# A change to a kernel

A Trainium2 kernel in raw Bass. Each change is traced through the code before it is run; then its result is given, and at the end why.

## The inputs

From the reference program:

~~~python
D_MODEL = 1024
BATCH = 1
SEQ = 1024
DEPTH = 2
D_CONV = 512
CONV_WIDTH = 31
N_HEADS = 8
D_HEAD_OUT = 64
D_ATTN = N_HEADS * D_HEAD_OUT
D_MIX = D_CONV + D_ATTN
Q_LORA = 256
KV_LORA = 128
N_IDX_HEADS = 8
D_IDX = 64
TOPK_MAX = 256
N_BUCKETS = 32
MAX_DISTANCE = 128
Q_BLOCK = 128
EPS = 1e-6
SPLIT_SIZES = (D_CONV, D_CONV, D_CONV, Q_LORA, KV_LORA, D_IDX, N_IDX_HEADS, D_ATTN)
D_IN_PROJ = sum(SPLIT_SIZES)
DEPTH_2 = 1
D_RG = D_MODEL
RG_BLOCK_W = 256
RG_BLOCKS = D_RG // RG_BLOCK_W
CONV_W = 4
RG_C = 8.0
HG_EXPAND = 128
HG_HEADS = D_MODEL // HG_EXPAND
HG_DK = HG_EXPAND
HG_DV = D_MODEL // HG_HEADS
HG_CHUNK = 32
F_MIN = 1e-30
D_FF = 4 * D_MODEL
NORM_EPS = 1e-6
SPLIT_SIZES_2 = (D_RG, D_RG, HG_HEADS * HG_DK, HG_HEADS * HG_DK, HG_HEADS * HG_DV, HG_HEADS * HG_DV, D_MODEL, D_MODEL)
D_IN = sum(SPLIT_SIZES_2)
SPLIT_POINTS = tuple(np.cumsum(SPLIT_SIZES_2)[:-1].tolist())
_drawn_inputs = setup_inputs
def setup_inputs(seed=0):
    out = dict(first_inputs(seed))
    for name, value in second_inputs(seed + 1).items():
        if name != "x":
            out[name + "_2"] = value
    return out
def setup_inputs(seed=0):
    import zlib
    import numpy as np
    out = dict(_drawn_inputs(seed))
    spreads = {}
    factors = {'conv_b': 2.841,
     'conv_ln_b': 3.891,
     'q_norm_g': 3.692,
     'norm_mix_2': 3.859,
     'b_r_2': 55.567,
     'b_i_2': 28.669,
     'hg_norm_2': 23.253,
     'norm_mlp_2': 12.406,
     'norm_final_2': 7.409,
     'conv_b_2': 5.228}
    for name, (base, spread) in spreads.items():
        noise = np.random.default_rng([zlib.crc32(name.encode()), seed]).standard_normal(out[name].shape)
        drawn = base * np.exp(spread * noise) if base else spread * noise
        out[name] = __import__('jax').numpy.asarray(drawn.astype(out[name].dtype))
    for name, factor in factors.items():
        out[name] = (out[name] * factor).astype(out[name].dtype)
    return out
~~~

## The kernel

This version passes the check below. Parts that the changes do not touch are left out, as marked.

~~~python
from contextlib import ExitStack
import concourse.bass as bass
import concourse.mybir as mybir
import numpy as np
F32, BF16, I32 = mybir.dt.float32, mybir.dt.bfloat16, mybir.dt.int32
ALU, ACT, AX = mybir.AluOpType, mybir.ActivationFunctionType, mybir.AxisListType
P = 128
T = 1024
NT = T // P
D = 1024
KT = D // P
LAYERS = 2
# ... lines 13 to 15 left out
EPS = 1e-6
NEG = -3.0e38
# ... lines 18 to 24 stand in the diff
CHUNKS += [(2, f"o{j}") for j in range(4)]
MLP = [("up", 0)] + [c for j in range(1, 16) for c in (("up", j), ("dn", j - 1))] + [("dn", 15)]
CHUNKS += [(2, f"{c}{j}") for c, j in MLP]
CHUNK_AT = {c: n for n, c in enumerate(CHUNKS)}
# ... lines 29 to 40 left out
    big = 16 + (np.log(nf / np.float32(16)) / np.float32(np.log(8.0)) * np.float32(16)).astype(np.int32)
# ... lines 42 to 57 left out
def build(nc, ap, events):
    ctx = ExitStack()
    with ctx:
# ... lines 61 to 63 left out
        s_act_setup = ctx.enter_context(nc.semaphore("act_setup"))
# ... lines 65 to 70 left out
        s_conv_act = ctx.enter_context(nc.semaphore("conv_act"))
        s_conv_dve = ctx.enter_context(nc.semaphore("conv_dve"))
        s_diag = ctx.enter_context(nc.semaphore("diag"))
        s_dve_setup = ctx.enter_context(nc.semaphore("dve_setup"))
        s_dve_step = ctx.enter_context(nc.semaphore("dve_step"))
        s_fin = ctx.enter_context(nc.semaphore("fin"))
        s_g_in = [ctx.enter_context(nc.semaphore(f"g_in{i}")) for i in range(2)]
        s_g_out = [ctx.enter_context(nc.semaphore(f"g_out{i}")) for i in range(4)]
        s_gemm = ctx.enter_context(nc.semaphore("gemm"))
        s_gp_in = ctx.enter_context(nc.semaphore("gp_in"))
        s_gr_in = [ctx.enter_context(nc.semaphore(f"gr_in{i}")) for i in range(2)]
        s_hf = ctx.enter_context(nc.semaphore("hf"))
        s_hgrn = ctx.enter_context(nc.semaphore("hgrn"))
        s_hgrn_act = ctx.enter_context(nc.semaphore("hgrn_act"))
        s_hgrn_dve = ctx.enter_context(nc.semaphore("hgrn_dve"))
        s_hot_in = ctx.enter_context(nc.semaphore("hot_in"))
        s_ht_hi = ctx.enter_context(nc.semaphore("ht_hi"))
        s_ht_lo = ctx.enter_context(nc.semaphore("ht_lo"))
        s_latent_act = ctx.enter_context(nc.semaphore("latent_act"))
        s_latent_dve = ctx.enter_context(nc.semaphore("latent_dve"))
        s_lmax = ctx.enter_context(nc.semaphore("lmax"))
# ... lines 92 to 94 left out
        s_ot_lo = ctx.enter_context(nc.semaphore("ot_lo"))
# ... lines 96 to 98 left out
        s_pt_lo = ctx.enter_context(nc.semaphore("pt_lo"))
        s_qt_hi = ctx.enter_context(nc.semaphore("qt_hi"))
        s_qt_lo = ctx.enter_context(nc.semaphore("qt_lo"))
        s_r2 = ctx.enter_context(nc.semaphore("r2"))
        s_read_act = ctx.enter_context(nc.semaphore("read_act"))
        s_relb_in = ctx.enter_context(nc.semaphore("relb_in"))
        s_relu = ctx.enter_context(nc.semaphore("relu"))
# ... lines 106 to 110 left out
        s_sq = ctx.enter_context(nc.semaphore("sq"))
        s_rb_out = ctx.enter_context(nc.semaphore("rb_out"))
        s_toep_in = ctx.enter_context(nc.semaphore("toep_in"))
        s_turn = ctx.enter_context(nc.semaphore("turn"))
# ... lines 115 to 117 left out
        s_w_split = ctx.enter_context(nc.semaphore("w_split"))
        s_weigh = ctx.enter_context(nc.semaphore("weigh"))
        s_x_in = [ctx.enter_context(nc.semaphore(f"x_in{i}")) for i in range(8)]
        s_x_old = [ctx.enter_context(nc.semaphore(f"x_old{i}")) for i in range(2)]
        s_x_out = [ctx.enter_context(nc.semaphore(f"x_out{i}")) for i in range(2)]
        s_x_sum = ctx.enter_context(nc.semaphore("x_sum"))
# ... lines 124 to 134 stand in the diff
        def mark(sem, *what, by=1):
            counts[sem.name] = counts.get(sem.name, 0) + by
            assert (sem.name, *what) not in seen, (sem.name, what)
            seen[(sem.name, *what)] = counts[sem.name]
            return by
        def also(sem, *what):
            seen[(sem.name, *what)] = counts[sem.name]
        def when(sem, *what):
            return events[(sem.name, *what)] if events else 1
# ... lines 144 to 156 left out
        ht_hi = sb("ht_hi", [P, KT, T], BF16)
        ht_lo = sb("ht_lo", [P, KT, T], BF16)
        AR = (nc.sbuf_usable_end - nc.sbuf_base) // 4 - 32
        arena = sb("arena", [P, AR])
# ... lines 161 to 168 left out
        def bf(at, n):
            return fl(at, n // 2).bitcast(BF16)
        def psum(name, shape):
            return ctx.enter_context(nc.psum_tensor(name, shape, F32))
        big = [psum("big0", [P, 1024]), psum("big1", [P, 1024])]
# ... lines 174 to 179 left out
        def take(pe, pool, *what):
            n = turns.get(pool, 0) % len(pools[pool])
            turns[pool] = turns.get(pool, 0) + 1
            before = last_use.get((pool, n))
            if before and events:
                sem, value = events[("read", *before)]
                pe.wait_ge(sems[sem], value)
            last_use[(pool, n)] = what
            slot[what] = n
            return pools[pool][n]
        def freed(sem, *what):
            seen[("read", *what)] = (sem.name, counts[sem.name])
        def tile(pool, *what):
            return pools[pool][slot[what]]
        def mm3(pe, out, a, b, start, stop):
            (ah, al), (bh, bl) = a, b
            pe.matmul(out, ah, bh, start=start, stop=False)
            pe.matmul(out, ah, bl, start=False, stop=False)
            return pe.matmul(out, al, bh, start=False, stop=stop)
        def chunk(l, name, kt):
            n = CHUNK_AT[(l, name)] % RING
            return [w[:, n, :].rearrange("p (k c) -> p k c", k=kt) for w in (w_hi, w_lo)]
        def v_(name, i, n=1):
            return vec[:, VEC[name] + i:VEC[name] + i + n]
        hT = (ht_hi, ht_lo)
        AP_ = ap
        DIAG = [diag[:, 0, :], diag[:, 1, :]]
        TP = T + TAPS - 1
        X_TOK = fl(0, 8192).rearrange("p (t d) -> p t d", t=NT)
        A_CONV = fl(0, 4 * TP).rearrange("p (c t) -> p c t", c=4)
        ACC = fl(4 * TP, 4096).rearrange("p (c t) -> p c t", c=4)
        at = 4 * TP + 4096
# ... lines 212 to 225 left out
        PB = [fl(at, 1024), fl(at + 1024, 1024)]
# ... lines 227 to 231 left out
        RBC = fl(at, 1024)
        at += 1024
        HF = [fl(at, 512), fl(at + 512, 512)]
        at += 1024
        OT = [[bf(at, 128), bf(at + 64, 128)], [bf(at + 128, 128), bf(at + 192, 128)]]
# ... lines 237 to 246 stand in the diff
        GB = [fl(at - 256 - 1024 - 1024 - 2048 - 4224 - 4096 + 1024 * i, 1024) for i in range(4)]
        cb = RBC.rearrange("p (k m) -> p k m", k=KT)
        GPR = HFW
        GLD = [HFW, RBC]
        def mask_of(tb):
            return causal[:, P:2 * P] if tb == 0 else causal[:, :] if tb == 1 else score[tb]
        def s_(at, n=1):
            return small[:, at:at + n]
# ... lines 255 to 261 stand in the diff
        at = 8192 + 2054
        XC = [fl(at + 1024 * c, 1024) for c in range(2)]
        XS = [bf(at + 2048, 2048).rearrange("p (k t) -> p k t", k=2), bf(at + 3072, 2048).rearrange("p (k t) -> p k t", k=2)]
# ... lines 265 to 285 left out
        FINISH = (10, 11)
        hsteps = [(c, st) for c in range(2) for st in ["diag"] + list(range(7)) + ["tr", "ds", "o", "ss"]]
# ... lines 288 to 294 stand in the diff
        @block.sync
        def _(sp):
# ... lines 297 to 310 left out
            for i in range(NT):
# ... lines 312 to 319 left out
                if i == 4:
                    sp.wait_ge(s_rb_out, when(s_rb_out))
                    sp.dma_start(TOEP, bass.AP(AP_["rb"].tensor, 0, [[1, P], [384, NH], [1, 2 * P]])).then_inc(s_toep_in, mark(s_toep_in, by=16))
            for n in range(RING):
                weights(n)
            for l in range(LAYERS):
# ... lines 326 to 334 stand in the diff
                            sp.wait_ge(s_conv_dve, when(s_conv_dve, "yc_lo", 0, 3))
                            sp.dma_start(GPR, AP_["g_post"][0:1, :].partition_broadcast(P)).then_inc(s_gp_in, mark(s_gp_in, 0, by=16))
                        ada(i)
                    sp.wait_ge(s_dve_setup, when(s_dve_setup, "gate_row", 0))
                    sp.dma_start(GPR, AP_["g_post"][1:2, :].partition_broadcast(P)).then_inc(s_gp_in, mark(s_gp_in, 1, by=16))
# ... lines 340 to 382 left out
        def _(pe):
            def gemm_f(l, name, ct, key, rhs=hT, kts=KT, cols=None, pool="big", cw=256, N=T):
                w = chunk(l, name, CH // cw)
                g = take(pe, pool, *key)
                c0 = ct * P if cols is None else cols[0]
                m = P if cols is None else cols[1] - cols[0]
                for half in range(N // 512):
                    for k in range(kts):
                        ins = mm3(pe, g[0:m, half * 512:(half + 1) * 512], [x[:, k, c0:c0 + m] for x in w],
                                  [x[:, k, half * 512:(half + 1) * 512] for x in rhs], k == 0, k == kts - 1)
                ins.then_inc(s_gemm, mark(s_gemm, *key))
            def chunk_used(l, name, sem):
                seen[("used", CHUNK_AT[(l, name)])] = (sem.name, counts[sem.name])
# ... lines 396 to 417 left out
            def transpose_x(l):
                for half in range(2):
                    for j in range(4):
                        pe.wait_ge(s_xn, when(s_xn, l, half * 4 + j))
                    for kp in range(4):
                        g = take(pe, "big", "hx", l, half, kp)
                        for kk in range(2):
                            for j in range(4):
                                k = 2 * kp + kk
# ... lines 427 to 432 stand in the diff
                    for j, s in enumerate(srcs):
                        ins = pe.matmul(g[:, half * 512:(half + 1) * 512], ones, s[:, half * 512:(half + 1) * 512],
                                        start=j == 0, stop=j == len(srcs) - 1)
                ins.then_inc(s_gemm, mark(s_gemm, *key))
            def out_proj(l, yT):
                for c in range(4):
                    pe.wait_ge(s_w_split, when(s_w_split, CHUNK_AT[(l, f"o{c}")]))
                    w = chunk(l, f"o{c}", KT)
                    for tp in range(4):
                        g = take(pe, "big", "y", l, c, tp)
                        for j in range(2):
                            t0 = (2 * tp + j) * P
                            for k in range(KT):
                                ins = mm3(pe, g[:, j * 512:j * 512 + 256], [x[:, k, t0:t0 + P] for x in yT],
                                          [x[:, k, :] for x in w], k == 0, k == KT - 1)
                        ins.then_inc(s_gemm, mark(s_gemm, "y", l, c, tp))
                    chunk_used(l, f"o{c}", s_gemm)
# ... lines 450 to 456 left out
            for l in range(LAYERS):
# ... lines 458 to 464 left out
                pe.wait_ge(s_w_split, when(s_w_split, CHUNK_AT[(l, "cq")]))
                gemm_f(l, "cq", 0, ("cq", l, 0))
                gemm_f(l, "cq", 1, ("cq", l, 1))
                chunk_used(l, "cq", s_gemm)
                pe.wait_ge(s_w_split, when(s_w_split, CHUNK_AT[(l, "kvk")]))
# ... lines 470 to 482 stand in the diff
                ones_sum(("kvs", l), [HFW])
                pe.wait_ge(s_w_split, when(s_w_split, CHUNK_AT[(l, "qi")]))
                w = chunk(l, "qi", 1)
                g = take(pe, "t", "wi", l)
# ... lines 487 to 512 left out
                for tb in range(2, NT):
                    N = (tb + 1) * P
                    for h in range(NH):
                        g = take(pe, "big", "s", l, tb, h)
                        r0 = (h % 2) * 64
                        for c0 in range(0, N, 512):
                            c1 = min(N, c0 + 512)
# ... lines 520 to 525 stand in the diff
                    gemm_f(l, "pw2", n, ("pw2", l, n), rhs=LN_T, kts=4, cw=512)
                chunk_used(l, "pw2", s_gemm)
                if l == 0:
                    pe.wait_ge(s_dve_setup, when(s_dve_setup, "cb"))
# ... lines 530 to 535 stand in the diff
                pe.wait_ge(s_latent_dve, when(s_latent_dve, "kvtok_lo", l))
                steps = [(tb, h) for tb in range(NT) for h in range(NH)]
                def queries(tb):
                    g = take(pe, "big", "qt", l, tb)
# ... lines 540 to 544 left out
                def logits(tb, h):
                    N = (tb + 1) * P
# ... lines 547 to 580 left out
                for i in range(n + 5):
# ... lines 582 to 590 left out
                        values(*steps[i - 5], g)
                    if 1 <= i <= n:
# ... lines 593 to 601 stand in the diff
                for c in ("xa", "f", "q"):
                    pe.wait_ge(s_w_split, when(s_w_split, CHUNK_AT[(2, f"{c}{b}")]))
                    gemm_f(2, f"{c}{b}", 0, (c, b, 0))
                    gemm_f(2, f"{c}{b}", 1, (c, b, 1))
# ... lines 606 to 608 left out
                for tp in range(4):
                    g = take(pe, "big", "v", b, tp)
                    for j in range(2):
                        t0 = (2 * tp + j) * P
# ... lines 613 to 617 left out
                def hgrn(c, st):
                    key = (b, c, st)
                    v = VT[:, :, c * P:(c + 1) * P]
                    if st == "diag":
                        pe.wait_ge(s_read_act, when(s_read_act, "q", b, c))
                        pe.wait_ge(s_hgrn_dve, when(s_hgrn_dve, "kf0", b, c))
                        for half in range(2):
                            g = take(pe, "t", "hs", *key, half)
                            for s in range(4):
                                t0 = (half * 4 + s) * P
                                ins = pe.matmul(g[:, s * P:(s + 1) * P], KF[c][:, t0:t0 + P], QE[c][:, t0:t0 + P], start=True, stop=True)
                            ins.then_inc(s_hgrn, mark(s_hgrn, *key, half))
                    elif st == "tr":
                        pe.wait_ge(s_hgrn_dve, when(s_hgrn_dve, "lvl", b, c, 6))
                        for half in range(2):
                            g = take(pe, "t", "hs", *key, half)
                            for s in range(4):
                                t0 = (half * 4 + s) * P
# ... lines 636 to 711 left out
        def _(act):
            def tok_norm(l, i, src, col_ssq, col_rstd, name):
                act.activation(HFW, src, ACT.Square, accum_out=s_(col_ssq + i)).then_inc(s_sq, mark(s_sq, name, l, i))
                act.wait_ge(s_sq, when(s_sq, name, l, i))
                act.activation(s_(col_rstd + i), s_(col_ssq + i), ACT.Sqrt, scale=1.0 / D, bias=s_(S_EPS)).then_inc(s_rms, mark(s_rms, name, l, i))
# ... lines 717 to 729 left out
            for l in range(LAYERS):
# ... lines 731 to 742 left out
                    act.activation(A_CONV[:, ct, TAPS - 1:TP], tile("big", "uv", l, ct)[:, :], ACT.Copy).then_inc(s_read_act, mark(s_read_act, "uv", l, ct))
                    freed(s_read_act, "uv", l, ct)
                    act.wait_ge(s_gemm, when(s_gemm, "ug", l, ct))
                    act.activation(ACC[:, ct, :], tile("big", "ug", l, ct)[:, :], ACT.Sigmoid).then_inc(s_read_act, mark(s_read_act, "ug", l, ct))
# ... lines 747 to 751 left out
                    g = tile("big", "cq", l, k)
# ... lines 753 to 758 left out
                act.activation(RAW, tile("big", "kv", l)[:, :], ACT.Copy).then_inc(s_latent_act, mark(s_latent_act, "kv_raw", l))
                act.activation(HFW, tile("big", "kv", l)[:, :], ACT.Square).then_inc(s_latent_act, mark(s_latent_act, "kv_sq", l))
                freed(s_latent_act, "kv", l)
                act.wait_ge(s_gemm, when(s_gemm, "ki", l))
                act.activation(RB, tile("big", "ki", l)[:, :], ACT.Copy).then_inc(s_latent_act, mark(s_latent_act, "ki_raw", l))
                act.activation(KID[0], tile("big", "ki", l)[:, :], ACT.Copy).then_inc(s_latent_act, mark(s_latent_act, "ki_hi", l))
                freed(s_latent_act, "ki", l)
                if l == 0:
                    act.wait_ge(s_ada_used, when(s_ada_used, 31))
# ... lines 768 to 781 stand in the diff
                freed(s_latent_act, "cqs", l)
                act.wait_ge(s_gemm, when(s_gemm, "kvs", l))
                act.activation(SQ[:, 0:T], tile("big", "kvs", l)[:, :], ACT.Sqrt, scale=1.0 / 128, bias=s_(S_EPS)).then_inc(s_latent_act, mark(s_latent_act, "kv_rms", l))
                freed(s_latent_act, "kvs", l)
                for k in range(2):
                    act.wait_ge(s_latent_dve, when(s_latent_dve, "cq_n", l, k))
                    act.activation(CQ[0][:, k, :], CQ_RAW[:, k, :], ACT.Copy).then_inc(s_latent_act, mark(s_latent_act, "cq_hi", l, k))
                act.wait_ge(s_latent_dve, when(s_latent_dve, "kv_n", l))
                act.activation(KVT[0], RAW, ACT.Copy).then_inc(s_latent_act, mark(s_latent_act, "kvt_hi", l))
                act.wait_ge(s_gemm, when(s_gemm, "kvtok", l))
                act.activation(KVK[0], tile("big", "kvtok", l)[:, :].rearrange("p (s c) -> p s c", s=NT), ACT.Copy).then_inc(s_latent_act, mark(s_latent_act, "kvtok_hi", l))
# ... lines 793 to 799 stand in the diff
                    act.activation(A_CONV_SQ[:, c, :], ACC[:, c, :], ACT.Square).then_inc(s_conv_act, mark(s_conv_act, "ln_sq", l, c))
                also(s_conv_act, "ln_sq", l)
                act.wait_ge(s_gemm, when(s_gemm, "var", l))
                act.activation(RBC, tile("big", "var", l)[:, :], ACT.Sqrt, scale=1.0 / DC, bias=s_(S_EPS)).then_inc(s_conv_act, mark(s_conv_act, "ln_rms", l))
# ... lines 804 to 812 left out
                for i, (tb, h) in enumerate(steps):
                    N = (tb + 1) * P
                    act.wait_ge(s_gemm, when(s_gemm, "s", l, tb, h))
                    if i >= 2:
# ... lines 817 to 826 stand in the diff
                    act.activation(ht_hi[:, n, :], GLD[n % 2], ACT.Copy).then_inc(s_conv_act, mark(s_conv_act, "yc_hi", l, n))
# ... lines 828 to 833 stand in the diff
                def queries(tb):
                    act.wait_ge(s_gemm, when(s_gemm, "qt", l, tb))
                    if tb >= 2:
                        act.wait_ge(s_gemm, when(s_gemm, "lg", l, tb - 2, NH - 1))
                    act.activation(QT[tb % 2][0], tile("big", "qt", l, tb)[:, :].rearrange("p (h t) -> p h t", h=NH), ACT.Copy,
                                   scale=float(P) ** (-0.5)).then_inc(s_qt_hi, mark(s_qt_hi, l, tb))
                queries(0)
                for i in range(n + 7):
                    if i < n and steps[i][1] == 0:
# ... lines 843 to 848 stand in the diff
                        for q0 in range(0, tb + 1, 4):
                            m = min(tb + 1, q0 + 4) - q0
                            act.wait_ge(s_turn, when(s_turn, "pt", l, tb, h, q0))
# ... lines 852 to 860 left out
                    if i < n:
                        tb, h = steps[i]
                        N = (tb + 1) * P
                        act.wait_ge(s_nmx, when(s_nmx, l, tb, h))
                        act.activation(PB[h % 2][:, 0:N], PB[h % 2][:, 0:N], ACT.Exp, bias=s_(S_NMX + h % 2), accum_out=s_(S_SUM + h % 2)).then_inc(s_prob, mark(s_prob, l, tb, h))
                        if h == 3 and tb < NT - 1:
                            queries(tb + 1)
                    if i >= 7 and steps[i - 7][1] % 2 == 1:
# ... lines 869 to 888 stand in the diff
                        act.wait_ge(s_hf, when(s_hf, l, half, k))
                        act.activation(ht_hi[:, k, half * 512:(half + 1) * 512], HF[k % 2], ACT.Copy).then_inc(s_ht_hi, mark(s_ht_hi, l, half, k))
            def evac(out, func, *key, **kw):
                act.wait_ge(s_gemm, when(s_gemm, *key))
                act.activation(out, tile("big", *key)[:, :], func, **kw).then_inc(s_read_act, mark(s_read_act, *key))
# ... lines 894 to 912 left out
                    g = tile("big", "f", b, c)
# ... lines 914 to 926 left out
                    act.activation(VT[:, 2 * tp:2 * tp + 2, :], tile("big", "v", b, tp)[:, :].rearrange("p (j c) -> p j c", j=2)[:, :, 0:256], ACT.Copy).then_inc(s_hgrn_act, mark(s_hgrn_act, "v_in", b, tp))
# ... lines 928 to 1017 left out
        def _(dve):
            steps_ = [0]
            def step(ins):
                steps_[0] += 1
                ins.then_inc(s_dve_step, 1)
                dve.wait_ge(s_dve_step, steps_[0])
# ... lines 1024 to 1030 left out
                step(dve.tensor_reduce(s_(S_T, 16), tile("big", "ada", l)[:, 0:128].rearrange("p (n k) -> p n k", k=8), AX.X, ALU.add))
# ... lines 1032 to 1040 left out
                step(dve.tensor_tensor(gate_row[:, l, :], gate_row[:, l, :], tile("big", "gate", l)[:, :], ALU.add))
# ... lines 1042 to 1053 left out
                        g = tile("big", "hx", l, half, kp)
# ... lines 1055 to 1071 left out
            for l in range(LAYERS):
# ... lines 1073 to 1106 left out
                freed(s_latent_dve, "wi", l)
                dve.wait_ge(s_latent_act, when(s_latent_act, "kvtok_hi", l))
                dve.tensor_tensor(KVK[1], tile("big", "kvtok", l)[:, :].rearrange("p (s c) -> p s c", s=NT), KVK[0], ALU.subtract).then_inc(s_latent_dve, mark(s_latent_dve, "kvtok_lo", l))
                freed(s_latent_dve, "kvtok", l)
# ... lines 1111 to 1117 stand in the diff
                for c in range(4):
                    dve.scalar_tensor_tensor(ACC[:, c, :], tile("big", "mean", l)[:, :], -1.0 / DC, ACC[:, c, :], ALU.mult, ALU.add).then_inc(s_conv_dve, mark(s_conv_dve, "ln_c", l, c))
                freed(s_conv_dve, "mean", l)
                dve.wait_ge(s_conv_act, when(s_conv_act, "ln_rms", l))
# ... lines 1122 to 1125 left out
                    dve.tensor_tensor(ACC[:, c, :], ACC[:, c, :], RBC, ALU.mult).then_inc(s_conv_dve, mark(s_conv_dve, "ln_z", l, c))
# ... lines 1127 to 1132 left out
                for i, (tb, h) in enumerate(steps):
                    N = (tb + 1) * P
                    w = s_(S_W + tb * 8 + h)
                    dve.wait_ge(s_relu, when(s_relu, l, i))
                    if h == 0:
# ... lines 1138 to 1140 left out
                        dve.tensor_scalar(score[tb], PB[i % 2][:, 0:N], w, None, ALU.mult).then_inc(s_acc, mark(s_acc, l, i))
                        dve.wait_ge(s_acc, when(s_acc, l, i))
                        step(dve.tensor_tensor(score[tb][:, N - P:N], score[tb][:, N - P:N], causal[:, P:2 * P], ALU.add))
                    else:
# ... lines 1145 to 1183 stand in the diff
                    count(lambda j: fbits[:, j:j + 1].bitcast(F32))
                    step(dve.tensor_scalar(hit, cnt, TOPK - 0.5, None, ALU.is_ge))
# ... lines 1186 to 1189 left out
                for j, tb in enumerate(TBS):
                    N = (tb + 1) * P
                    thr = fbits[:, j:j + 1].bitcast(F32)
                    eq, run = PB[0][:, 0:N], PB[1][:, 0:N]
                    step(dve.tensor_scalar(eq, score[tb], thr, None, ALU.is_equal))
                    step(dve.tensor_tensor_scan(run, eq, eq, 0.0, ALU.add, ALU.max))
# ... lines 1196 to 1201 stand in the diff
                    dve.wait_ge(s_qt_hi, when(s_qt_hi, l, tb))
                    dve.scalar_tensor_tensor(QT[tb % 2][1], tile("big", "qt", l, tb)[:, :].rearrange("p (h t) -> p h t", h=NH), float(P) ** (-0.5),
                                             QT[tb % 2][0], ALU.mult, ALU.subtract).then_inc(s_qt_lo, mark(s_qt_lo, l, tb))
                    freed(s_qt_lo, "qt", l, tb)
                queries(0)
                for i in range(n + 8):
# ... lines 1208 to 1212 left out
                    if i < n:
                        tb, h = steps[i]
                        N = (tb + 1) * P
# ... lines 1216 to 1218 left out
                        dve.tensor_tensor_reduce(PB[h % 2][:, 0:N], tile("big", "lg", l, tb, h)[:, 0:N], mask_of(tb), 1.0, NEG, ALU.add, ALU.max,
                                                 s_(S_NMX + h % 2)).then_inc(s_lmax, mark(s_lmax, l, tb, h))
# ... lines 1221 to 1238 left out
                    if 6 <= i < n + 6:
# ... lines 1240 to 1243 left out
                        if i >= 10 and h % 2 == 0:
                            before = steps[i - 10]
                            dve.wait_ge(s_ya_lo, when(s_ya_lo, l, before[0], before[1] // 2))
                        dve.tensor_tensor(YF[r0:r0 + 64, h // 2 % 2, :], tile("o", "o", l, i - 1)[r0:r0 + 64, P:2 * P], GR[tb % 2][r0:r0 + 64, h // 2, :], ALU.mult).then_inc(s_ya, mark(s_ya, l, tb, h))
                        freed(s_ya, "o", l, i - 1)
                    if 8 <= i and steps[i - 8][1] % 2 == 1:
# ... lines 1250 to 1261 stand in the diff
            dve.tensor_tensor(LB, v_("lb", 0, 8), v_("lb", 0, 8), ALU.subtract).then_inc(s_dve_setup, mark(s_dve_setup, "lb_d"))
            dve.wait_ge(s_act_setup, when(s_act_setup, "lam_exp"))
            step(dve.tensor_scalar(Z2, E_, 2.0, None, ALU.add))
# ... lines 1265 to 1413 left out
                    dve.tensor_tensor(x, x, tile("big", "y", 2, c, tp)[:, :].rearrange("p (j c) -> p j c", j=2)[:, :, 0:256], ALU.add).then_inc(s_x_y, mark(s_x_y, c, tp))
# ... lines 1415 to 1434 left out
                        dve.tensor_tensor(XR[:, t, :], XR[:, t, :], tile("big", "dn", j, t)[:, :], ALU.add).then_inc(s_x_sum, mark(s_x_sum, j, t))
# ... lines 1436 to 1445 left out
def pack(inputs):
    f = {k: np.asarray(v) for k, v in inputs.items()}
    w = np.zeros((len(CHUNKS), P, CH), np.float32)
    def put(l, name, *parts):
        at = 0
        for a in parts:
            a = a.reshape(-1, P, a.shape[-1]).transpose(1, 0, 2)
            k = a.shape[1]
            w[CHUNK_AT[(l, name)]].reshape(P, k, -1)[:, :, at:at + a.shape[2]] = a
            at += a.shape[2]
    for l in range(LAYERS):
        wi = f["w_in"][l]
# ... lines 1458 to 1464 stand in the diff
        q[:, 0:1024] = f["w_qidx"][l].reshape(2, P, 512).transpose(1, 0, 2).reshape(P, 1024)
        q[:, 1024:1088] = wi[:, 1984:1992].reshape(KT, P, 8).transpose(1, 0, 2).reshape(P, 64)
        put(l, "uq", f["w_uq"][l])
        w[CHUNK_AT[(l, "uv")]][:, 0:512] = f["w_uv"][l].transpose(1, 0, 2).reshape(P, 512)
# ... lines 1469 to 1485 left out
def pack_2(f, put, w):
    wi = f["w_in_2"][0]
    at = {c: i * D for i, c in enumerate(["xa", "ga", "q", "f", "v", "gg", "ma", "mb"])}
# ... lines 1489 to 1497 left out
def kernel(**inputs):
# ... lines 1499 to 1502 left out
    for _ in range(2):
# ... lines 1504 to 1508 left out
        ap["gs"] = nc.dram_tensor("gs", (8, P, T), F32, kind="Internal").ap()
# ... lines 1510 to 1512 left out
~~~

## The check

Each version is built for the chip and then run in the instruction-level simulator with its race detector on. The run must end, and the outputs must be finite and agree with the reference within bounds. A version can fail by a data race, a semaphore race, a deadlock, NaN or inf, wrong values, a read of memory that it has not written, or a refusal by the build. The simulator fills memory that was never written with NaN and refuses most reads of bytes that still belong to an earlier tile.

## Change 1, to the kernel above

~~~diff
--- before.py
+++ after.py
@@ -18,7 +18,8 @@
 CH = 2048
 RING = 3
 DC = 512
-L_CHUNKS = ["u0", "u1", "u2", "u3", "cq", "kvk", "g0", "g1", "g2", "g3", "qi", "uq", "uv", "pw2", "o0", "o1", "o2", "o3"]
+L_CHUNKS = ["u0", "u1", "u2", "u3", "cq", "kvk", "g0", "g1", "qi", "g2", "g3", "pw2", "oc0", "oc1",
+            "uq", "uv", "oa0", "oa1"]
 B_CHUNKS = ["xa", "f", "q", "v", "ri", "ga", "ma", "gg", "mb"]
 CHUNKS = [(l, c) for l in range(LAYERS) for c in L_CHUNKS]
 CHUNKS += [(2, f"{c}{b}") for b in range(4) for c in B_CHUNKS]
@@ -124,11 +125,13 @@
         s_x_y = ctx.enter_context(nc.semaphore("x_y"))
         s_xn = ctx.enter_context(nc.semaphore("xn"))
         s_xnew = ctx.enter_context(nc.semaphore("xnew"))
+        s_y_half = ctx.enter_context(nc.semaphore("y_half"))
+        s_chosen = ctx.enter_context(nc.semaphore("chosen"))
         s_y_tok = ctx.enter_context(nc.semaphore("y_tok"))
         s_ya = ctx.enter_context(nc.semaphore("ya"))
         s_ya_hi = ctx.enter_context(nc.semaphore("ya_hi"))
         s_ya_lo = ctx.enter_context(nc.semaphore("ya_lo"))
-        readers = (s_act_setup, s_conv_act, s_conv_dve, s_dve_setup, s_dve_step, s_gemm, s_hf, s_hgrn_act, s_hgrn_dve, s_latent_act, s_latent_dve, s_lmax, s_ot_lo, s_pt_lo, s_qt_lo, s_read_act, s_relu, s_weigh, s_x_sum, s_x_y, s_y_tok, s_ya)
+        readers = (s_act_setup, s_conv_act, s_conv_dve, s_dve_setup, s_dve_step, s_gemm, s_hf, s_hgrn_act, s_hgrn_dve, s_latent_act, s_latent_dve, s_lmax, s_ot_lo, s_pt_lo, s_qt_lo, s_read_act, s_relu, s_weigh, s_x_sum, s_x_y, s_y_half, s_y_tok, s_ya)
         sems = {s.name: s for s in readers}
         counts = {}
         seen = {}
@@ -237,10 +240,12 @@
         at += 256
         B1_END = at
         assert B1_END <= tail
+        TBS = range(2, NT)
         sc_at = [0, 0]
         for tb in range(2, NT):
             sc_at.append(sc_at[-1] + (0 if tb == 2 else tb * P))
         score = [None, None] + [SC[:, sc_at[tb]:sc_at[tb] + (tb + 1) * P] for tb in range(2, NT)]
+        is_over = [None, None] + [bf(at - 256 - 1024 - 1024 - 2048 + sc_at[tb] // 2, (tb + 1) * P) for tb in TBS]
         HFW = fl(at - 256 - 1024, 1024)
         A_CONV_SQ = fl(0, 4096).rearrange("p (c t) -> p c t", c=4)
         LN_T = [bf(4 * TP, 4096).rearrange("p (c t) -> p c t", c=4), bf(4 * TP + 2048, 4096).rearrange("p (c t) -> p c t", c=4)]
@@ -255,7 +260,6 @@
         S_SSQ, S_RSTD, S_SSQ2, S_RSTD2, S_GS, S_W, S_NMX, S_SUM, S_RIN = 0, 8, 16, 24, 32, 96, 160, 162, 164
         S_CNT, S_KEEP, S_T, S_C, S_EPS = 168, 176, 184, 240, 248
         GSL = [s_(S_GS + 16 * i, 16) for i in range(4)]
-        TBS = range(2, NT)
         Y2 = [bf(0, 8192).rearrange("p (k t) -> p k t", k=KT), bf(4096, 8192).rearrange("p (k t) -> p k t", k=KT)]
         XAP = fl(8192, 2054).rearrange("p (c t) -> p c t", c=2)
         R_ = [fl(8192, 1024), fl(8192 + 1027, 1024)]
@@ -288,7 +292,6 @@
         ADA_PIECES = [(0, n, k) for n in range(4) for k in range(KT)] + [(0, n, k) for n in (4, 5) for k in range(KT)]
         ADA_PIECES += [(1, n, k) for n in range(6) for k in range(KT)]
         ADA_AT = {p: i for i, p in enumerate(ADA_PIECES)}
-        JUNK2 = [PB[0], PB[1]]
         def x_out(sp, l, i):
             sp.wait_ge(s_xnew, when(s_xnew, l, i))
             sp.dma_start(AP_["xs"][l][i * P:(i + 1) * P, :], PB[i % 2]).then_inc(s_x_out[i % 2], mark(s_x_out[i % 2], l, i, by=16))
@@ -326,9 +329,9 @@
                 sp.dma_start(gate_row[:, l, :], AP_["b_gate"][l:l + 1, :].partition_broadcast(P)).then_inc(s_b_gate_in, mark(s_b_gate_in, l, by=16))
             for n in range(RING, len(CHUNKS)):
                 weights(n)
-                if n == CHUNK_AT[(0, "o2")]:
-                    for ct in range(8):
-                        sp.wait_ge(s_g_out[ct % 4], when(s_g_out[ct % 4], 0, ct))
+                if n == CHUNK_AT[(0, "uq")]:
+                    for ct in range(4):
+                        sp.wait_ge(s_g_out[ct], when(s_g_out[ct], 0, ct))
                     sp.wait_ge(s_gemm, when(s_gemm, "s", 0, NT - 1, NH - 1))
                     for i in range(32, 96):
                         if i == 40:
@@ -427,6 +430,24 @@
                                 ins = pe.transpose(g[:, kk * 512 + j * P:kk * 512 + (j + 1) * P],
                                                    X_TOK[:, half * 4 + j, k * P:(k + 1) * P], ident)
                         ins.then_inc(s_gemm, mark(s_gemm, "hx", l, half, kp))
+            def gates(l, c):
+                pe.wait_ge(s_w_split, when(s_w_split, CHUNK_AT[(l, f"g{c}")]))
+                gemm_f(l, f"g{c}", 0, ("g", l, 2 * c))
+                gemm_f(l, f"g{c}", 1, ("g", l, 2 * c + 1))
+                chunk_used(l, f"g{c}", s_gemm)
+            def out_half(l, part, yT):
+                for c in range(2):
+                    pe.wait_ge(s_w_split, when(s_w_split, CHUNK_AT[(l, f"o{part}{c}")]))
+                    w = chunk(l, f"o{part}{c}", 4)
+                    for tp in range(4):
+                        g = take(pe, "big", "y" + part, l, c, tp)
+                        for j in range(2):
+                            t0 = (2 * tp + j) * P
+                            for k in range(4):
+                                ins = mm3(pe, g[:, j * 512:(j + 1) * 512], [x[:, k, t0:t0 + P] for x in yT],
+                                          [x[:, k, :] for x in w], k == 0, k == 3)
+                        ins.then_inc(s_gemm, mark(s_gemm, "y" + part, l, c, tp))
+                    chunk_used(l, f"o{part}{c}", s_gemm)
             def ones_sum(key, srcs):
                 g = take(pe, "big", *key)
                 for half in range(2):
@@ -470,13 +491,8 @@
                 gemm_f(l, "kvk", 0, ("kv", l))
                 gemm_f(l, "kvk", 1, ("ki", l))
                 chunk_used(l, "kvk", s_gemm)
-                for c in range(4):
-                    pe.wait_ge(s_w_split, when(s_w_split, CHUNK_AT[(l, f"g{c}")]))
-                    gemm_f(l, f"g{c}", 0, ("g", l, 2 * c))
-                    gemm_f(l, f"g{c}", 1, ("g", l, 2 * c + 1))
-                    if c < 3:
-                        chunk_used(l, f"g{c}", s_gemm)
-                chunk_used(l, "g3", s_gemm)
+                gates(l, 0)
+                gates(l, 1)
                 pe.wait_ge(s_latent_act, when(s_latent_act, "cq_sq", l))
                 ones_sum(("cqs", l), [SQ[:, 0:1024], SQ[:, 1024:2048]])
                 pe.wait_ge(s_latent_act, when(s_latent_act, "kv_sq", l))
@@ -520,6 +536,8 @@
                             ins = mm3(pe, g[:, c0:c1], [x[r0:r0 + 64, h // 2, tb * P:(tb + 1) * P] for x in QI],
                                       [x[r0:r0 + 64, c0:c1] for x in KID], True, True)
                         ins.then_inc(s_gemm, mark(s_gemm, "s", l, tb, h))
+                gates(l, 2)
+                gates(l, 3)
                 pe.wait_ge(s_w_split, when(s_w_split, CHUNK_AT[(l, "pw2")]))
                 pe.wait_ge(s_conv_dve, when(s_conv_dve, "ln_lo", l, 3))
                 for n in range(4):
@@ -530,6 +548,8 @@
                     ada_gate(0)
                     ada_cols(1)
                     ada_gate(1)
+                pe.wait_ge(s_conv_dve, when(s_conv_dve, "yc_lo", l, 3))
+                out_half(l, "c", [x[:, 0:4, :] for x in hT])
                 pe.wait_ge(s_w_split, when(s_w_split, CHUNK_AT[(l, "uq")]))
                 pe.wait_ge(s_w_split, when(s_w_split, CHUNK_AT[(l, "uv")]))
                 uq, uv = chunk(l, "uq", 2), chunk(l, "uv", 1)
@@ -593,9 +613,8 @@
                         turn(*steps[i - 1])
                 chunk_used(l, "uq", s_gemm)
                 chunk_used(l, "uv", s_weigh)
-                pe.wait_ge(s_conv_dve, when(s_conv_dve, "yc_lo", l, 3))
                 pe.wait_ge(s_ya_lo, when(s_ya_lo, l, NT - 1, 3))
-                out_proj(l, hT)
+                out_half(l, "a", [x[:, 4:8, :] for x in hT])
             transpose_x(2)
             pe.wait_ge(s_ht_lo, when(s_ht_lo, "all", 2))
             for b in range(4):
@@ -768,14 +787,12 @@
                 else:
                     act.wait_ge(s_weigh, when(s_weigh, "uv", l - 1, NT - 1, NH - 1))
                     act.wait_ge(s_xn, when(s_xn, l, NT - 1))
-                for ct in range(8):
+                for ct in range(4):
                     act.wait_ge(s_gemm, when(s_gemm, "g", l, ct))
-                    if ct >= 4:
-                        act.wait_ge(s_g_out[(ct - 4) % 4], when(s_g_out[(ct - 4) % 4], l, ct - 4))
-                    act.activation(GB[ct % 4], tile("big", "g", l, ct)[:, :], ACT.Silu).then_inc(s_read_act, mark(s_read_act, "g", l, ct))
+                    act.activation(GB[ct], tile("big", "g", l, ct)[:, :], ACT.Silu).then_inc(s_read_act, mark(s_read_act, "g", l, ct))
                     freed(s_read_act, "g", l, ct)
                     act.wait_ge(s_read_act, when(s_read_act, "g", l, ct))
-                    act.dma_start(AP_["gs"][ct], GB[ct % 4]).then_inc(s_g_out[ct % 4], mark(s_g_out[ct % 4], l, ct, by=16))
+                    act.dma_start(AP_["gs"][ct], GB[ct]).then_inc(s_g_out[ct], mark(s_g_out[ct], l, ct, by=16))
                 act.wait_ge(s_gemm, when(s_gemm, "cqs", l))
                 act.wait_ge(s_latent_dve, when(s_latent_dve, "ki_lo", l))
                 act.activation(RB, tile("big", "cqs", l)[:, :], ACT.Sqrt, scale=1.0 / 256, bias=s_(S_EPS)).then_inc(s_latent_act, mark(s_latent_act, "cq_rms", l))
@@ -793,7 +810,7 @@
                 for n in range(4):
                     act.wait_ge(s_gemm, when(s_gemm, "qi", l, n))
                     for j in range(4):
-                        act.wait_ge(s_g_out[(4 + j) % 4], when(s_g_out[(4 + j) % 4], l, 4 + j))
+                        act.wait_ge(s_g_out[j], when(s_g_out[j], l, j))
                     act.activation(QI[0][:, n, :], tile("big", "qi", l, n)[:, :], ACT.Copy).then_inc(s_latent_act, mark(s_latent_act, "qi_hi", l, n))
                 for c in range(4):
                     act.wait_ge(s_conv_dve, when(s_conv_dve, "ln_c", l, c))
@@ -817,10 +834,19 @@
                         act.wait_ge(s_acc, when(s_acc, l, i - 2))
                     act.activation(PB[i % 2][:, 0:N], tile("big", "s", l, tb, h)[:, 0:N], ACT.Relu).then_inc(s_relu, mark(s_relu, l, i))
                     freed(s_relu, "s", l, tb, h)
+                act.wait_ge(s_conv_dve, when(s_conv_dve, "ln_z", l, 3))
+                act.wait_ge(s_latent_dve, when(s_latent_dve, "kvtok_lo", l))
+                act.wait_ge(s_gemm, when(s_gemm, "kvs", l))
+                for ct in range(4, 8):
+                    act.wait_ge(s_gemm, when(s_gemm, "g", l, ct))
+                    if ct >= 6:
+                        act.wait_ge(s_g_out[ct - 6], when(s_g_out[ct - 6], l, ct - 2))
+                    act.activation(GLD[ct % 2], tile("big", "g", l, ct)[:, :], ACT.Silu).then_inc(s_read_act, mark(s_read_act, "g", l, ct))
+                    freed(s_read_act, "g", l, ct)
+                    act.wait_ge(s_read_act, when(s_read_act, "g", l, ct))
+                    act.dma_start(AP_["gs"][ct], GLD[ct % 2]).then_inc(s_g_out[ct % 4], mark(s_g_out[ct % 4], l, ct, by=16))
                 for n in range(2):
-                    act.wait_ge(s_conv_dve, when(s_conv_dve, "ln_z", l, 3))
-                    act.wait_ge(s_latent_dve, when(s_latent_dve, "kvtok_lo", l))
-                    act.wait_ge(s_gemm, when(s_gemm, "kvs", l))
+                    act.wait_ge(s_g_out[n + 2], when(s_g_out[n + 2], l, n + 6))
                     act.dma_start(GLD[n], AP_["gs"][n]).then_inc(s_g_in[n], mark(s_g_in[n], l, n, by=16))
                 for n in range(4):
                     act.wait_ge(s_conv_dve, when(s_conv_dve, "yc", l, n))
@@ -828,6 +854,12 @@
                     if n < 2:
                         act.wait_ge(s_conv_dve, when(s_conv_dve, "yc_lo", l, n))
                         act.dma_start(GLD[n % 2], AP_["gs"][n + 2]).then_inc(s_g_in[n % 2], mark(s_g_in[n % 2], l, n + 2, by=16))
+                for c in range(2):
+                    for tp in range(4):
+                        act.wait_ge(s_gemm, when(s_gemm, "yc", l, c, tp))
+                        act.activation(X_TOK[:, 2 * tp:2 * tp + 2, c * 512:(c + 1) * 512], tile("big", "yc", l, c, tp)[:, :].rearrange("p (j c) -> p j c", j=2),
+                                       ACT.Copy).then_inc(s_y_half, mark(s_y_half, l, c, tp))
+                        freed(s_y_half, "yc", l, c, tp)
                 steps = [(tb, h) for tb in range(NT) for h in range(NH)]
                 n = len(steps)
                 act.wait_ge(s_conv_dve, when(s_conv_dve, "yc_lo", l, 3))
@@ -843,6 +875,10 @@
                         tb = steps[i][0]
                         if tb >= 2:
                             act.wait_ge(s_ya, when(s_ya, l, tb - 2, NH - 1))
+                        else:
+                            act.wait_ge(s_chosen, when(s_chosen, l))
+                            for ct in range(4):
+                                act.wait_ge(s_g_out[ct], when(s_g_out[ct], l, ct + 4))
                         act.dma_start(GR[tb % 2], AP_["gs"][4:8, :, tb * P:(tb + 1) * P].rearrange("c p t -> p c t")).then_inc(s_gr_in[tb % 2], mark(s_gr_in[tb % 2], l, tb, by=16))
                     if 2 <= i < n + 2:
                         tb, h = steps[i - 2]
@@ -869,20 +905,13 @@
                         tb, h = steps[i - 7]
                         act.wait_ge(s_ya, when(s_ya, l, tb, h))
                         act.activation(ht_hi[:, 4 + h // 2, tb * P:(tb + 1) * P], YF[:, h // 2 % 2, :], ACT.Copy).then_inc(s_ya_hi, mark(s_ya_hi, l, tb, h // 2))
-                for c in range(4):
-                    for tp in range(4):
-                        act.wait_ge(s_gemm, when(s_gemm, "y", l, c, tp))
-                        act.activation(X_TOK[:, 2 * tp:2 * tp + 2, c * 256:(c + 1) * 256], tile("big", "y", l, c, tp)[:, :].rearrange("p (j c) -> p j c", j=2)[:, :, 0:256], ACT.Copy).then_inc(s_y_tok, mark(s_y_tok, l, c, tp))
-                        freed(s_y_tok, "y", l, c, tp)
-                        if c == 3:
-                            for i in (2 * tp, 2 * tp + 1):
-                                act.wait_ge(s_y_tok, when(s_y_tok, l, c, tp))
-                                act.wait_ge(s_ya_lo, when(s_ya_lo, l, NT - 1, 3))
-                                if i:
-                                    act.wait_ge(s_sq, when(s_sq, "x", l + 1, i - 1))
-                                tok_norm(l, i, X_TOK[:, i, :], S_SSQ, S_RSTD, "y")
-                                act.wait_ge(s_xnew, when(s_xnew, l, i))
-                                tok_norm(l + 1, i, PB[i % 2], S_SSQ2, S_RSTD2, "x")
+                for i in range(NT):
+                    act.wait_ge(s_y_tok, when(s_y_tok, l, 1, i // 2))
+                    if i:
+                        act.wait_ge(s_sq, when(s_sq, "x", l + 1, i - 1))
+                    tok_norm(l, i, X_TOK[:, i, :], S_SSQ, S_RSTD, "y")
+                    act.wait_ge(s_xnew, when(s_xnew, l, i))
+                    tok_norm(l + 1, i, PB[i % 2], S_SSQ2, S_RSTD2, "x")
             def ht_part(l):
                 for half in range(2):
                     for k in range(KT):
@@ -1111,7 +1140,7 @@
                 for n in range(4):
                     dve.wait_ge(s_latent_act, when(s_latent_act, "qi_hi", l, n))
                     for j in range(4):
-                        dve.wait_ge(s_g_out[(4 + j) % 4], when(s_g_out[(4 + j) % 4], l, 4 + j))
+                        dve.wait_ge(s_g_out[j], when(s_g_out[j], l, j))
                     dve.tensor_tensor(QI[1][:, n, :], tile("big", "qi", l, n)[:, :], QI[0][:, n, :], ALU.subtract).then_inc(s_latent_dve, mark(s_latent_dve, "qi_lo", l, n))
                     freed(s_latent_dve, "qi", l, n)
                 dve.wait_ge(s_gemm, when(s_gemm, "mean", l))
@@ -1145,39 +1174,39 @@
                         dve.wait_ge(s_acc, when(s_acc, l, i - 1))
                         dve.scalar_tensor_tensor(score[tb], PB[i % 2][:, 0:N], w, score[tb], ALU.mult, ALU.add).then_inc(s_acc, mark(s_acc, l, i))
                 dve.wait_ge(s_acc, when(s_acc, l, len(steps) - 1))
-                for n in range(4):
-                    dve.wait_ge(s_gemm, when(s_gemm, "pw2", l, n))
-                    dve.wait_ge(s_g_in[n % 2], when(s_g_in[n % 2], l, n))
-                    dve.wait_ge(s_turn, when(s_turn, "wi", l))
-                    dve.tensor_tensor(GLD[n % 2], tile("big", "pw2", l, n)[:, :], GLD[n % 2], ALU.mult).then_inc(s_conv_dve, mark(s_conv_dve, "yc", l, n))
-                    freed(s_conv_dve, "pw2", l, n)
-                    dve.wait_ge(s_conv_act, when(s_conv_act, "yc_hi", l, n))
-                    dve.tensor_tensor(ht_lo[:, n, :], GLD[n % 2], ht_hi[:, n, :], ALU.subtract).then_inc(s_conv_dve, mark(s_conv_dve, "yc_lo", l, n))
-                dve.wait_ge(s_conv_dve, when(s_conv_dve, "yc_lo", l, 3))
-                if l == 0:
-                    dve.tensor_copy(cb, s_(S_C, 8).unsqueeze(2).broadcast_to((P, 8, P))).then_inc(s_dve_setup, mark(s_dve_setup, "cb"))
                 nb = len(TBS)
                 u, cand, flip, fbits, hit = [smalli[:, 8 * i:8 * i + nb] for i in range(5)]
                 cnt = s_(S_CNT, nb)
-                junk = PB[0]
                 def count(thr, op=ALU.is_ge):
                     for j, tb in enumerate(TBS):
                         N = (tb + 1) * P
-                        ins = dve.tensor_scalar(JUNK2[j % 2][:, 0:N], score[tb], thr(j), 0.0, op, ALU.add, accum_out=cnt[:, j:j + 1])
-                        if j < nb - 1:
-                            step(ins)
+                        ins = dve.tensor_scalar(is_over[tb], score[tb], thr(j), 0.0, op, ALU.add, accum_out=cnt[:, j:j + 1])
                     step(ins)
+                def gated_convolution():
+                    for n in range(4):
+                        dve.wait_ge(s_gemm, when(s_gemm, "pw2", l, n))
+                        dve.wait_ge(s_g_in[n % 2], when(s_g_in[n % 2], l, n))
+                        dve.wait_ge(s_turn, when(s_turn, "wi", l))
+                        dve.tensor_tensor(GLD[n % 2], tile("big", "pw2", l, n)[:, :], GLD[n % 2], ALU.mult).then_inc(s_conv_dve, mark(s_conv_dve, "yc", l, n))
+                        freed(s_conv_dve, "pw2", l, n)
+                        dve.wait_ge(s_conv_act, when(s_conv_act, "yc_hi", l, n))
+                        dve.tensor_tensor(ht_lo[:, n, :], GLD[n % 2], ht_hi[:, n, :], ALU.subtract).then_inc(s_conv_dve, mark(s_conv_dve, "yc_lo", l, n))
+                    dve.wait_ge(s_conv_dve, when(s_conv_dve, "yc_lo", l, 3))
+                    if l == 0:
+                        dve.tensor_copy(cb, s_(S_C, 8).unsqueeze(2).broadcast_to((P, 8, P))).then_inc(s_dve_setup, mark(s_dve_setup, "cb"))
                 count(lambda j: 0.0)
                 step(dve.tensor_scalar(hit, cnt, TOPK - 0.5, None, ALU.is_ge))
                 step(dve.tensor_scalar(u, hit, 31, None, ALU.logical_shift_left))
                 step(dve.tensor_scalar(flip, u, 31, None, ALU.arith_shift_right))
                 step(dve.tensor_scalar(flip, flip, 0x7fffffff, -1, ALU.bitwise_and, ALU.bitwise_xor))
                 for bit in range(30, -1, -1):
-                    if l == 0 and bit == 26:
+                    if bit == 25:
+                        gated_convolution()
+                    if l == 0 and bit == 19:
                         gate(0)
-                    if l == 0 and bit == 20:
+                    if l == 0 and bit == 14:
                         ada(1)
-                    if l == 0 and bit == 15:
+                    if l == 0 and bit == 9:
                         gate(1)
                     step(dve.tensor_scalar(cand, u, 1 << bit, None, ALU.bitwise_or))
                     step(dve.tensor_tensor(fbits, cand, flip, ALU.bitwise_xor))
@@ -1196,6 +1225,7 @@
                     step(dve.scalar_tensor_tensor(eq, run, s_(S_KEEP + j), eq, ALU.is_le, ALU.mult))
                     step(dve.scalar_tensor_tensor(eq, score[tb], thr, eq, ALU.is_gt, ALU.add))
                     step(dve.tensor_scalar(score[tb], eq, -1.0, -NEG, ALU.add, ALU.mult))
+                dve.engine_nop().then_inc(s_chosen, mark(s_chosen, l))
                 steps = [(tb, h) for tb in range(NT) for h in range(NH)]
                 n = len(steps)
                 def queries(tb):
@@ -1250,12 +1280,24 @@
                         tb, h = steps[i - 8]
                         dve.wait_ge(s_ya_hi, when(s_ya_hi, l, tb, h // 2))
                         dve.tensor_tensor(ht_lo[:, 4 + h // 2, tb * P:(tb + 1) * P], YF[:, h // 2 % 2, :], ht_hi[:, 4 + h // 2, tb * P:(tb + 1) * P], ALU.subtract).then_inc(s_ya_lo, mark(s_ya_lo, l, tb, h // 2))
-                for i in range(NT):
+                def residual(i):
                     rstd("y", l, i, S_RSTD)
                     step(dve.scalar_tensor_tensor(X_TOK[:, i, :], X_TOK[:, i, :], s_(S_RSTD + i), gate_row[:, l, :], ALU.mult, ALU.mult))
                     dve.wait_ge(s_x_old[i % 2], when(s_x_old[i % 2], l, i))
                     dve.tensor_tensor(PB[i % 2], PB[i % 2], X_TOK[:, i, :], ALU.add).then_inc(s_xnew, mark(s_xnew, l, i))
                     normalise(l + 1, i, PB[i % 2])
+                for c in range(2):
+                    for tp in range(4):
+                        dve.wait_ge(s_gemm, when(s_gemm, "ya", l, c, tp))
+                        dve.wait_ge(s_y_half, when(s_y_half, l, c, tp))
+                        y = X_TOK[:, 2 * tp:2 * tp + 2, c * 512:(c + 1) * 512]
+                        dve.tensor_tensor(y, y, tile("big", "ya", l, c, tp)[:, :].rearrange("p (j c) -> p j c", j=2), ALU.add).then_inc(s_y_tok, mark(s_y_tok, l, c, tp))
+                        freed(s_y_tok, "ya", l, c, tp)
+                        if c == 1 and tp:
+                            residual(2 * tp - 2)
+                            residual(2 * tp - 1)
+                residual(6)
+                residual(7)
             dve.tensor_copy(GSL[2][:, 8:16], v_("norm_mix", 0, 8)).then_inc(s_dve_setup, mark(s_dve_setup, "gain", 2))
             dve.tensor_copy(GSL[3][:, 8:16], v_("norm_mlp", 0, 8)).then_inc(s_dve_setup, mark(s_dve_setup, "gain", 3))
             E_, Z_, Z2, PL = [SCOL[:, 32 + 8 * i:40 + 8 * i] for i in range(4)]
@@ -1458,7 +1500,9 @@
         for ct in range(4):
             put(l, f"u{ct}", wi[:, ct * P:(ct + 1) * P], wi[:, DC + ct * P:DC + (ct + 1) * P])
             put(l, f"g{ct}", wi[:, 1024 + ct * 256:1024 + (ct + 1) * 256] if ct < 2 else wi[:, 1992 + (ct - 2) * 256:1992 + (ct - 1) * 256])
-            put(l, f"o{ct}", f["w_out"][l][:, ct * 256:(ct + 1) * 256])
+        for c in range(2):
+            put(l, f"oc{c}", f["w_out"][l][0:DC, c * 512:(c + 1) * 512])
+            put(l, f"oa{c}", f["w_out"][l][DC:, c * 512:(c + 1) * 512])
         put(l, "cq", wi[:, 1536:1792])
         put(l, "kvk", wi[:, 1792:1920], wi[:, 1920:1984], wi[:, 1920:1984])
         q = w[CHUNK_AT[(l, "qi")]]
~~~

### Trace

1. The hunks in order.
 - `L_CHUNKS`: order changes, with `oc0/oc1` and `oa0/oa1` for `o0..o3`.
 - Semaphores: `s_y_half` and `s_chosen` added; `s_y_half` joins `readers`.
 - `TBS` moves up; new `is_over[tb]`, bf16 views at `at - 256 - 1024 - 1024 - 2048`.
 - `JUNK2` (`PB[0]`, `PB[1]`) goes.
 - SP: the ada prefetch hangs on `uq`, waiting on `s_g_out[0..3]`.
 - PE: `gates` and `out_half`; gates 2 and 3 move after the scores; `out_half "c"` runs before `uq`.
 - ACT: gates 0..3 stay in `GB`; gates 4..7 go through `GLD` (`HFW`, `RBC`); `yc` is evacuated to `X_TOK`; `GR` waits on `s_chosen`; norms get a loop of their own.
 - DVE: `count` writes `is_over` and steps once; `gated_convolution` moves to bit 25; `ya` is added into `X_TOK`; `residual` is new.
 - `pack`: `w_out` is split by rows and column halves.

2. Chunk order and ring. With `RING = 3`, layer 0 has `qi` 8, `g2` 9, `g3` 10, `pw2` 11, `oc0` 12, `oc1` 13, `uq` 14. PE consumes g0, g1, qi, g2, g3, pw2, oc0, oc1, uq, uv, oa0, oa1, in list order. `uq` shares slot 14 % 3 = 2 with `pw2`. Could SP stall PE? SP waits there for `"s", 0, 7, 7`, which PE issues before `gates(l, 2)`. Chunks 12 and 13 are already requested, and the ada matrices between `pw2` and `oc0` are fed by the SP loop that follows. No printed wait closes a cycle.

3. `out_half` shapes. A chunk has 2048 columns; `chunk(..., 4)` gives [P, 4, 512], matching `pack`, whose 512 rows make 4 blocks of 512 columns. Output `g[:, j*512:(j+1)*512]` is 512 fp32, one 2 KiB bank, as the Trainium skill's PSUM page requires. Part "c" uses `hT` rows 0..3 and part "a" rows 4..7; these match `w_out` rows 0..511 and 512..1023. The sum is right.

4. `yc` evacuation into `X_TOK` (arena words 0..8191). `LN_T` spans 4216..8311 and is the operand of `pw2`. PE issues `yc` after `pw2`, and ACT waits for `"yc"`, whose increment is attached to a later matmul; the Trainium skill's TensorE page says matmuls complete in program order. `LN_T` is finished with. DVE's add waits for both `ya` and `s_y_half`, and `residual(i)` follows all c = 1 parts of its tp. That closes.

5. `s_g_out`. In layer 0 each of the four counts 16 after ct 0..3 and 32 after ct 4..7. ACT waits for the first value before `qi_hi`, hence before issuing ct 4 much later, so the two increments do not overlap. The `GLD[n]` loads wait on `s_g_out[n + 2]` at `n + 6`: ct 6 used `GLD[0]`, ct 7 `GLD[1]`. The buffer is drained before reload. For ct 6 and 7, `s_g_out[ct - 6]` at ct - 2 covers the earlier store from the same buffer. Closed.

6. Extent of `is_over`. The builder loop gives `sc_at`: tb 2 → 0, tb 3 → 384, tb 4 → 896, tb 5 → 1536, tb 6 → 2304, tb 7 → 3200. `score[7]` is 1024 wide, so SC ends at 4224, which matches the constant 4224 in `GB`. Halved, `is_over` starts at words 0, 192, 448, 768, 1152, 1600. `bf(at, n)` takes `n // 2` words: tb 7 takes 512, words 1600..2111. The views are mutually disjoint, but end at 2112 words, while the term subtracted for the block is 2048. What lies in the next 64 words?

7. The allocations after that block are printed: `RBC = fl(at, 1024)`, `at += 1024`, `HF` with `at += 1024`, `OT` with `at += 256`, then `B1_END = at`. So at the `is_over` line `RBC` begins at `at - 256 - 1024 - 1024` = `at - 2304`. `is_over[7]` starts at `at - 4352 + 1600` = `at - 2752` and ends at `at - 2240`. Words `at - 2304` to `at - 2241` are `RBC[0:64]`. The last 128 bf16 results of tb 7 land there, on all partitions. The left-out lines before `RBC` do not affect this overlap.

8. Who uses `RBC` while `count` runs? `GLD = [HFW, RBC]`. ACT, after its last `s_relu`, executes `act.activation(GLD[ct % 2], ..., ACT.Silu)`: ct 5 and ct 7 write `RBC`, DMAs read it out to `gs[5]` and `gs[7]`, and `act.dma_start(GLD[n], AP_["gs"][n])` with n = 1 fills it. DVE waits for the last `s_acc` and runs `count(lambda j: 0.0)`, writing `is_over[7]`, then the counts for bits 30..26, all before `gated_convolution()` at bit 25.

9. Is anything ordering the two? DVE's first `s_g_in` or `s_turn` wait among these is inside `gated_convolution`, after six counts. `count` itself waits only through `step` on `s_dve_step`. Its last knowledge of ACT is `s_relu` for the last step, which precedes the Silu in ACT's program. In the other direction ACT waits for `"ln_z"`, `"kvtok_lo"`, `"kvs"`, `"g"` and `s_g_out`; none follows a count. So ACT's write of `RBC`, the DMA reads and refill are unordered with DVE's writes there. The removed `JUNK2` kept this output in `PB`, and the gated product preceded `count`.

10. The second use. After the convolution at l = 0, DVE writes `cb` into `RBC`, marks `"cb"`, and PE reads it for the ada matrices; the counts of bits 25 to 20 write `RBC[0:64]` with no wait on those matmuls. This is another race, with finite damage to the `k = 0` columns.

11. Remaining places. `count` drops the intermediate steps: outputs are now separate and `accum_out` columns differ, so no same-engine hazard arises between them, and the final step comes on the last. `is_over` holds 0 or 1 in bf16 with `cnt` fp32 from `small`, so the accumulation is not low precision. `GR` waits on `s_chosen`, issued after the last `score` step; whether the other occupants of the 2048 words are protected rests on left-out lines. `s_y_half` is in `readers`, as `take` requires.

12. Weighing. The build shows no certain refusal and no cycle. The 64-word spill of `is_over[7]` into `RBC`, concurrent with ACT's Silu and gate DMAs in layer 0, has no ordering on any schedule. It is met before the `cb` conflict or any comparison of values. The forecast is a data race in SBUF.

Verdict before the run: it fails with a data race (chance of passing: 4 in 100).

### Result

The version failed with a data race.

~~~text
RaceCondition: Single-core race (core 0)
WRITE(arena) without proper synchronization with prior op WRITE(arena) which is DVE instruction #297, but this WRITE is only synchronized with DVE instructions through #257.
Prior Instruction I-24221 : DVE TensorScalarPtr out=[dt.bfloat16@arena_set+46704:[[60924, 128], [1, 1024]], dt.float32@small_set+173:[[256, 128], [1, 1]]] in=[dt.float32@arena_set+20728:[[30462, 128], [1, 1024]], dt.float32@smalli_set+29:[[64, 128], [1, 1]], 0] op0=AluOpType.is_ge reverse0=False op1=AluOpType.add reverse1=False apply_transpose=False is_tensor_scalar_addr=False is_scalar_tensor_tensor=False is_tensor_tensor_scan=False negate_second_output=False  update:S[dve_step]++1
Current Instruction I-20791 : ACT Activation wait:S[gemm]>=83 out=[dt.float32@arena_set+23800:[[30462, 128], [1, 1024]]] in=[dt.float32@big1_set:[[1024, 128], [1, 1024]], 0, 1, 0] func=ActivationFunctionType.Silu  update:S[read_act]++1
~~~

## Trying a fix

Steps 6 to 9 found it. DVE's prior write is `is_over[7]`: bf16 offset 46704 is word 23352, ending at 23864. ACT's Silu writes `RBC` from 23800. The views need 2112 words but have 2048; the repair tried here fits them there and steps where two share words.

~~~diff
--- before.py
+++ after.py
@@ -246,5 +246,5 @@
             sc_at.append(sc_at[-1] + (0 if tb == 2 else tb * P))
         score = [None, None] + [SC[:, sc_at[tb]:sc_at[tb] + (tb + 1) * P] for tb in range(2, NT)]
-        is_over = [None, None] + [bf(at - 256 - 1024 - 1024 - 2048 + sc_at[tb] // 2, (tb + 1) * P) for tb in TBS]
+        is_over = [None, None] + [bf(at - 256 - 1024 - 1024 - 2048 + sc_at[tb] // 2 - (64 if tb > 2 else 0), (tb + 1) * P) for tb in TBS]
         HFW = fl(at - 256 - 1024, 1024)
         A_CONV_SQ = fl(0, 4096).rearrange("p (c t) -> p c t", c=4)
@@ -1182,4 +1182,6 @@
                         N = (tb + 1) * P
                         ins = dve.tensor_scalar(is_over[tb], score[tb], thr(j), 0.0, op, ALU.add, accum_out=cnt[:, j:j + 1])
+                        if tb == 2:
+                            step(ins)
                     step(ins)
                 def gated_convolution():
~~~

`is_over[7]` now covers words 1536 to 2047 of the block and stops at `RBC`, so both its gate use and `cb` are clear. Only `is_over[2]` and `is_over[3]` overlap, and the added step orders them; later views stay disjoint. The left-out occupants of the 2048 words, likely `PB`, and the new early use of `X_TOK` remain the risks. The evidence favours a pass, though a hidden second fault is possible. Chance of passing: 77 in 100.

The patched version passed the check.

The pass confirms that keeping tb 7 inside the 2048 words, with a step between tb 2 and tb 3, removes the race; the patched version was not run on a chip. This cures the fault and gives up only the unstepped run from tb 2 to tb 3 in each count. Neither hunk was run alone. That `PB` occupies the block is a guess at left-out lines, which the pass does not prove.

## Why change 1 failed

Two engines' writes to the same bytes need a semaphore wait between them, because each engine runs its own instruction stream; the Trainium skill's page "Trainium Architecture — The Big Picture" calls unsynchronised concurrent access to the same memory a real hazard. Before the change ACT's gate Silus wrote only `GB`, and the counts wrote their 0/1 results only to `PB`. On a chip, 0/1 results could replace gate data.

The trace in hindsight. The forecast named the right kind of failure and the right pair. Steps 6 to 9 decided it, and they hold. Step 10, the `cb` conflict, is a second fault on paper that no run showed by itself; the patched version removes it too, since its tb 7 view stops at `RBC`. Step 11 left the block's other occupants to left-out lines; the patched version keeps the counts in that block and keeps the `s_chosen` wait, and the check found no conflict there.

To carry over. When scratch views are packed at computed offsets over older buffers, add the last view's start and length and compare its end with the next named buffer; if it crosses, find every engine using that buffer's aliases and a wait ordering each.
